# Attention, causal pooling and routed experts with cache updates

A Trainium2 kernel in raw Bass, and a series of changes to it. Each change is traced through the code, then its result is given.

The kernel runs one program per engine in a block and orders them with named semaphores, counted per tile, chunk, round or copy. Layer 0 does windowed attention over three groups and layer 1 does causal pooling. Each layer ends in a router and a loop over expert pairs whose round counts are read at run time from `rounds_i`. The residual `hT` stays in SBUF, and the matrix products go through eight PSUM tensors, `bank[0]` to `bank[7]`, which are reused from phase to phase. The shifted copies of the sample caches are cut into `pieces` and started from the sync and activation queues between other work, each adding 16 to `cache_copied`.

## The inputs

The reference program's inputs, by name, type and shape:

~~~text
x_prompt: float32 [1, 256, 1024]
x_sample: float32 [8, 1, 1024]
cache_kv_w128: float32 [1, 8, 128, 2, 16, 64]
cache_kv_w512: float32 [1, 8, 512, 2, 16, 64]
cache_kv_w2048: float32 [1, 8, 2048, 2, 16, 64]
state_pool: float32 [1, 8, 15, 1024]
w_qkv: float32 [1, 1024, 9216]
q_norm: float32 [1, 3, 64]
k_norm: float32 [1, 3, 64]
w_o: float32 [1, 1024, 1024]
rel_bias: float32 [32, 48]
attn_norm: float32 [1, 1024]
pool_norm: float32 [1, 1024]
pool_w: float32 [1, 4, 256, 256]
pool_b: float32 [1, 1024]
pool_scale: float32 [1, 1024]
ffn_norm: float32 [2, 1024]
router_group_w: float32 [2, 1024, 4]
router_group_b: float32 [2, 4]
router_expert_w: float32 [2, 1024, 16]
router_expert_b: float32 [2, 16]
w_gate: float32 [2, 16, 1024, 512]
w_up: float32 [2, 16, 1024, 512]
w_down: float32 [2, 16, 512, 1024]
~~~

## The kernel

This version passes the check below. Parts that the changes do not touch are left out, as marked.

~~~python
from contextlib import ExitStack
import concourse.bass as bass
from concourse import mybir
ALU = mybir.AluOpType
ACT = mybir.ActivationFunctionType
F32 = mybir.dt.float32
I32 = mybir.dt.int32
AX_X = mybir.AxisListType.X
ds = bass.ds
P = 128
DILATIONS = (1, 4, 16)
WINDOWS = (128, 512, 2048)
POOL_WINDOWS = (2, 4, 8, 16)
NEG = -1e30
RMS_EPS = 1e-6
class Chain:
    def __init__(self, eng, sem):
        self.eng, self.sem, self.base, self.k, self.i, self.per = eng, sem, 0, 0, 0, 0
    def __call__(self, instruction):
        instruction.then_inc(self.sem, 1)
        self.k += 1
        self.eng.wait_ge(self.sem, self.i * self.per + (self.base + self.k))
    def enter(self, i, per, first=0):
        self.base += self.k - first * per
        self.k, self.i, self.per = 0, i, per
    def leave(self, end):
        assert self.k == self.per, (self.k, self.per)
        self.base += end * self.per
        self.k, self.i, self.per = 0, 0, 0
def build(nc, x_prompt, x_sample, cache_w128, cache_w512, cache_w2048, state_pool, w_qkv, q_norm,
# ... lines 31 to 34 left out
    _, SEQ, D = x_prompt.shape
    NS = x_sample.shape[0]
    T = SEQ + NS
    KT = D // P
    G = len(WINDOWS)
    NB, GH = rel_bias.shape
    H = GH // G
    HD = D // H
    PAIRS = H // 2
    BH = NS * H
    NE = w_gate.shape[1]
    FT = w_gate.shape[3] // P
    NG = router_group_w.shape[2]
    EPG = NE // NG
    NR = NG + NE
    LAYERS = w_gate.shape[0]
    STATE = state_pool.shape[2]
    BV = 3 * P
    CW = 512
    SLOT = KT * CW
    TPC = CW // P
    NZ = 3 * KT
    NQK = 2 * KT
    CHUNKS = G * NZ // TPC
    caches = (cache_w128, cache_w512, cache_w2048)
    kv_p, kv_s = (kv128_p, kv512_p, kv2048_p), (kv128_s, kv512_s, kv2048_s)
    HALF = NS // 2
    CAP = 64
    NP = NE // 2
    MAX_ROUNDS = LAYERS * NP * -(-T // CAP)
    assert SEQ == 2 * P and BH == P and KT * P == D and LAYERS == 2 and NZ // TPC == 6
    v_dram = nc.dram_tensor("v_of_samples", [G, NS, D], F32, kind="Internal").ap()
    bias_dram = nc.dram_tensor("bias_by_distance", [H, G, BV], F32, kind="Internal").ap()
    with ExitStack() as ctx:
        def sb(name, shape):
            return ctx.enter_context(nc.sbuf_tensor(name, shape, F32))
        def sem(name):
            return ctx.enter_context(nc.semaphore(name))
# ... lines 73 to 82 left out
        NVEC = 6 * KT + 2 * G
# ... lines 84 to 98 left out
        rounds_i = ctx.enter_context(nc.sbuf_tensor("rounds_i", [1, LAYERS * (NP + 1)], I32))
        same_head = sb("same_head", [BH, H])
        def slot(s):
            if s < 4:
                return ring_lo[:, s * SLOT:(s + 1) * SLOT]
            return region_a[:, (s - 4) * SLOT:(s - 3) * SLOT]
        qk = region_a[:, 0:G * 2 * KT * T].rearrange("p (g w k t) -> p g w k t", g=G, w=2, k=KT)
        v_tok = region_a[:, G * 2 * KT * T:].rearrange("p (b g c) -> p b g c", b=2, g=G)
        def cut(start, shape, region=scratch):
            n = 1
            for s in shape:
                n *= s
            assert start + n <= region.shape[1], (start, n)
            names = "abcd"[:len(shape)]
            v = region[:, start:start + n]
            if len(shape) > 1:
                v = v.rearrange(f"p ({' '.join(names)}) -> p {' '.join(names)}",
                                **{c: s for c, s in zip(names, shape)})
            return v
# ... lines 118 to 164 left out
        PAD = POOL_WINDOWS[-1]
# ... lines 166 to 172 left out
        pool_tok = cut(A0 + 7328, (D,), region_a)
        ybuf = cut(A0 + 8352, (2, T), region_a)
        zs_tmp = cut(A0 + 8880, (2, NS), region_a)
        wide_ext = cut(A0 + 8896, (2, 2, PAD + SEQ), region_a)
        bank = [ctx.enter_context(nc.psum_tensor(f"bank{n}", [P, 512], F32)) for n in range(8)]
        spread_bank = [bank[n] for n in (2, 3, 6, 7)]
        z_bank = [bank[n] for n in (0, 1, 6, 7)]
        x_landed, ident_landed, vecs_landed = sem("x_landed"), sem("ident_landed"), sem("vecs_landed")
        tri_landed = sem("tri_landed")
        bias_parts_landed, consts_landed = sem("bias_parts_landed"), sem("consts_landed")
        cache_copied = sem("cache_copied")
        ring_full = [sem(f"ring_full{n}") for n in range(6)]
        dve_own, pool_own = sem("dve_own"), sem("pool_own")
        setup_done, vecs_turned, bias_made = sem("setup_done"), sem("vecs_turned"), sem("bias_made")
# ... lines 187 to 226 left out
        BIAS_BANK = (3, 4, 5)
        TILES = G * NZ
        def qk_count(tile):
            return tile // NZ * NQK + tile % NZ
        def tiles_until(count):
            return (count - 1) // NQK * NZ + (count - 1) % NQK + 1
        COPIES = {"first_chunks": 7, "chunk": (3, 3, 3), "last_chunks": 3, "sample_half": (2, 0), "head": (1, 2), "heads_end": 3,
                  "router_0": 7, "pair": (((1, 0, 0), (1, 0, 1)), ((1, 0, 1), (1, 0, 1))), "pool": 14}
        ATTN_G, POOL_G, FFN_G, POOL_B, POOL_S = 0, KT, (2 * KT, 3 * KT), 4 * KT, 5 * KT
        QK_G = 6 * KT
        N_CONSTS = 5 + 2 * LAYERS
        N_ROUTER = 2 * LAYERS
        SENT_PER_G = 4
        RING_KV = CHUNKS // 3
        RING_WO = RING_KV + 2
# ... lines 242 to 248 left out
        SLOTS = ((2, 3, 4), (5, 0, 1))
        FIRST_USES = (RING_WO + 1, RING_WO + 1, RING_WO, 0, 0, 0)
        def by_weight_row(v, n):
            return v.rearrange("t (p k) -> t k p", k=n)
        def norm_sums(pe, n):
            for k in range(KT):
                pe.wait_ge(squares_ready, n * KT + k + 1)
                last = nc.tensor.matmul(bank[7][:, 0:T], ones[:], sq[:, k, :], start=(k == 0), stop=(k == KT - 1))
            last.then_inc(sums_ready, 1)
        def norm_root(act_e, n, h_done, first, per_k=1):
            for k in range(KT):
                act_e.wait_ge(h_done, first + k * per_k)
                nc.scalar.activation(sq[:, k, :], hT[:, k, :], ACT.Square).then_inc(squares_ready, 1)
            act_e.wait_ge(sums_ready, n + 1)
            nc.scalar.activation(rstd[:, 0, :], bank[7][:, 0:T], ACT.Sqrt, bias=epsc[:, 0:1], scale=1.0 / D).then_inc(root_ready, 1)
        def norm_apply(dve, chain, n, gain):
            dve.wait_ge(root_ready, n + 1)
            chain(nc.vector.reciprocal(rstd[:, 1, :], rstd[:, 0, :]))
            for k in range(KT):
                nc.vector.scalar_tensor_tensor(out=uT[:, k, :], in0=hT[:, k, :], scalar=vecs[:, gain + k:gain + k + 1],
                                               in1=rstd[:, 1, :], op0=ALU.mult, op1=ALU.mult).then_inc(u_ready, 1)
        def all_rounds(eng, layer, one_round, pair_start=None, chain=None):
            eng.wait_ge(rounds_ready, layer + 1)
            with eng.Fori(0, NP) as p:
                first, end = (eng.value_load(rounds_i[0:1, ds(p + (layer * (NP + 1) + n), 1)], min_val=n, max_val=MAX_ROUNDS)
                              for n in range(2))
                if pair_start is not None:
                    chain.enter(p, 2)
                    pair_start(layer, p)
                with eng.Fori(first, end) as q:
                    one_round(q, p)
            if chain is not None:
                chain.leave(NP)
        def rounds_before(eng, layer, n=0):
            if layer == 0 and n == 0:
                return 0
            at = layer * (NP + 1) + (n if n else -1)
            return eng.value_load(rounds_i[0:1, at:at + 1], min_val=1, max_val=MAX_ROUNDS)
        PIECES = (1, 4, 16)
        moved = []
        for src, out, n in zip(caches, kv_s, PIECES):
            m = (src.shape[2] - 1) * 2 * D
            moved.append([v[0].rearrange("b l w h e -> b (l w h e)")[:, at:at + m].rearrange("b (n x y) -> b n x y", n=n, x=16)
                          for v, at in ((out, 0), (src, 2 * D))])
        pieces = [(g, b, n) for g in range(G) for b in range(NS) for n in range(PIECES[g])]
        ACT_PIECES = (7, 14)
        def move(eng, g, b, n):
            eng.dma_start(moved[g][0][b, n], moved[g][1][b, n]).then_inc(cache_copied, 16)
        @block.sync
        def _(sp):
            sp.dma_start(x_tok[:, 0:2, :], x_prompt[0].rearrange("(b p) c -> p b c", p=P)).then_inc(x_landed, 16)
            sp.dma_start(x_tok[0:NS, 2, :], x_sample[:, 0, :]).then_inc(x_landed, 16)
            moves_begun = []
            def move_next(count):
                for g, b, n in pieces[len(moves_begun):len(moves_begun) + count]:
                    move(sp, g, b, n)
                    moves_begun.append((g, b, n))
            for c in range(3):
                sp.dma_start(slot(c).rearrange("p (k n) -> p k n", k=KT), qkv_chunks[c]).then_inc(ring_full[c], 16)
            sp.wait_ge(bias_parts_landed, 32)
            move_next(5)
            sp.wait_ge(bias_stored, 16)
            move_next(COPIES["first_chunks"])
            for c in range(3, CHUNKS):
                sp.wait_ge(z_ready, (c - 2) * TPC)
                sp.dma_start(slot(c % 3).rearrange("p (k n) -> p k n", k=KT), qkv_chunks[c]).then_inc(ring_full[c % 3], 16)
                move_next(COPIES["chunk"][c % 3])
            def bias_load(h, b):
                sp.dma_start(bias_t[:, b], bass.AP(tensor=bias_dram.tensor, offset=h * (G * BV),
                                                   ap=[[1, P], [BV, G], [1, SEQ]])).then_inc(bias_landed[b], 16)
            for half in range(2):
                for g in range(G):
                    if half:
                        sp.wait_ge(pv_s_ready, g + 1)
                    else:
                        sp.wait_ge(z_ready, G * NZ - (2 - g) * TPC)
                    sp.dma_start(slot(g).rearrange("p (b c) -> p b c", b=HALF), v_strided[g][half]).then_inc(ring_full[g], 16)
                    if half == 0 and g < 2:
                        move_next(COPIES["last_chunks"])
# ... lines 328 to 337 left out
            def expert(e, odd, what):
                s = SLOTS[odd][what]
                sp.dma_start(slot(s).rearrange("p (k f) -> p k f", k=FT if what == 2 else KT), expert_w[what][e]).then_inc(ring_full[s], 16)
            expert(0, 0, 0)
            move_next(3)
            for h in range(4, H):
                sp.wait_ge(biased, h - 3)
                bias_load(h, h % 4)
                move_next(COPIES["head"][h % 2])
            move_next(COPIES["heads_end"])
            sp.wait_ge(biased, H)
            expert(0, 0, 1)
            sp.wait_ge(qk_staged, PAIRS)
            sp.wait_ge(v_staged, PAIRS)
            expert(0, 0, 2)
            expert(1, 1, 0)
            move_next(4)
            sp.wait_ge(wo_ready, KT)
            expert(1, 1, 1)
            expert(1, 1, 2)
            move_next(COPIES["router_0"])
            def next_pair(pair, rounds, copies):
                for what, used, per in ((0, gates_done, 1), (1, ups_done, 1), (2, y_half, 2)):
                    sp.wait_ge(used, rounds * per)
                    for odd in range(2):
                        expert(pair * 2 + odd, odd, what)
                    move_next(copies[what])
            def rounds_at(layer, p):
                at = layer * (NP + 1) + p
                return sp.value_load(rounds_i[0:1, at:at + 1], min_val=1, max_val=MAX_ROUNDS)
            sp.wait_ge(rounds_ready, 1)
            for p in range(1, NP + 1):
                next_pair(p, rounds_at(0, p), COPIES["pair"][0][p % 2])
            move_next(COPIES["pool"])
            sp.wait_ge(rounds_ready, 2)
            for p in range(1, NP):
                next_pair(p + NP, rounds_at(1, p), COPIES["pair"][1][p % 2])
            move_next(len(pieces) - sum(ACT_PIECES) - len(moves_begun))
            for b in range(3):
                sp.wait_ge(y_ready, 2 * (b + 1))
                if b < 2:
                    sp.dma_start(y_prompt[0, b * P:(b + 1) * P, :], y_tok[:, b, :]).then_inc(y_sent, 16)
                else:
                    sp.dma_start(y_sample[:, 0, :], y_tok[0:NS, b, :]).then_inc(y_sent, 16)
            sp.wait_ge(y_sent, 48)
            sp.wait_ge(cache_copied, 16 * len(pieces))
        @block.gpsimd
        def _(pool):
            pool.dma_start(pool_s[0, :, 0:STATE - 1, :].rearrange("b s c -> b (s c)"),
                           state_pool[0, :, 1:STATE, :].rearrange("b s c -> b (s c)")).then_inc(tokens_sent, 16)
            pool.dma_start(tri[:], c_tri).then_inc(tri_landed, 16)
            for g in range(G):
                def load_k(b):
                    pool.dma_start(slot(3)[:, b % 4 * D:(b % 4 + 1) * D], k_strided[g][b]).then_inc(k_landed[b % 4], 16)
                def spread_q(b):
                    at = 32 * (b // 3 + 1)
                    if b in (0, 2):
                        pool.wait_ge(zn_kept, g * NQK + (NQK if b else NQK - 1))
                    if b >= 1:
                        pool.wait_ge(q_spread, g * NS + b)
                    pool.wait_ge(bias_stored, 16)
                    nc.gpsimd.partition_broadcast(q_rep[b % 2][:, :], q_row[at:at + 1, b % 3, :], channels=P).then_inc(q_spread, 1)
# ... lines 400 to 433 left out
                pool.dma_start(kv_s[g][0, :, kv_s[g].shape[2] - 1].rearrange("b w h e -> b w (h e)"),
                               qkv_s[0:NS, 1:3, :]).then_inc(tokens_sent, 16)
            def stage_qk(pair, u):
                one = ds(pair, 1)
                for blk in range(2):
                    nc.gpsimd.tensor_copy(q_st[:, u, :, blk * P:(blk + 1) * P][:, :, ::-1],
                                          qk[:, :, 0, one, blk * P:(blk + 1) * P].rearrange("p g a t -> p (g a) t"))
                nc.gpsimd.tensor_copy(k_st[:, u], qk[:, :, 1, one, 0:SEQ].rearrange("p g a t -> p (g a) t")).then_inc(qk_staged, 1)
            def stage_v(pair, u):
                nc.gpsimd.tensor_copy(v_st[:, u].rearrange("p b (g c) -> p b g c", g=G),
                                      v_tok[:, :, :, ds(pair * P, P)]).then_inc(v_staged, 1)
            pool.wait_ge(tokens_sent, 16 * SENT_PER_G * G + 16)
            for pair in range(2):
# ... lines 447 to 457 left out
            def carry(place):
                return nc.gpsimd.tensor_tensor(small[:, place:place + 1], epsc[:, 0:1], epsc[:, 0:1], ALU.add)
            def pair_start(layer, p):
                e = p * 2
                chain(nc.gpsimd.tensor_copy(pair_at[:, 0], position[:, :, ds(e, 2)]))
                chain(nc.gpsimd.tensor_copy(pair_at[:, 1], gates[:, :, ds(e, 2)]))
                carry(56)
            def make_pick(i):
# ... lines 466 to 479 left out
                carry(58)
                nc.gpsimd.tensor_scalar(pair_at[:, 0], pair_at[:, 0], -float(CAP), None, ALU.add).then_inc(shifted, 1)
                pool.wait_ge(shifted, i + 1)
                carry(59)
            def pool_widest():
# ... lines 485 to 495 left out
                chain(nc.gpsimd.tensor_tensor(wide_ext[:, 1 - at, :, PAD:], wide_ext[:, at, :, PAD:],
                                              inv_count[:, gi:gi + 1, :].to_broadcast([P, 2, SEQ]), ALU.mult))
                nc.gpsimd.tensor_tensor(pool_z[:, 2 * gi:2 * gi + 2, 0:SEQ], wide_ext[:, 1 - at, :, PAD:], u2, ALU.subtract).then_inc(wide_pooled, 1)
            pool.wait_ge(consts_landed, 16 * N_CONSTS)
            carry(55).then_inc(place_made, 1)
# ... lines 501 to 506 left out
        def _(ac):
            dma = ac.dma_start
            dma(ident[:], c_ident).then_inc(ident_landed, 16)
            for at, v in ((ATTN_G, attn_norm[0]), (POOL_G, pool_norm[0]), (POOL_B, pool_b[0]), (POOL_S, pool_scale[0])):
                dma(vec_rows[at:at + KT, :], v.rearrange("(k p) -> k p", p=P)).then_inc(vecs_landed, 16)
# ... lines 512 to 531 left out
            for i in range(TILES + 4):
# ... lines 533 to 542 left out
                if i >= 4:
# ... lines 544 to 557 left out
                    if what == 2:
                        nc.scalar.activation(v_tok[:, :, g, at], src[:, 0:2 * P].rearrange("p (b c) -> p b c", b=2), ACT.Copy)
                    nc.scalar.activation(qkv_s[0:NS, what, at], src[0:NS, 2 * P:3 * P], ACT.Copy).then_inc(z_stored, 1)
            ac.wait_ge(s_rows_ready, 1)
            nc.scalar.activation(s_rows[:, :, :], s_rows[:, :, :], ACT.Exp, bias=small[:, 36:37],
# ... lines 563 to 565 left out
            ac.wait_ge(z_turned, G * NZ)
            dma(v_new[0:G * NS, :], v_dram.rearrange("g b c -> (g b) c")).then_inc(v_new_landed, 16)
            for layer in range(LAYERS):
                dma(wr[:, layer, :, 0:NG], router_group_w[layer].rearrange("(k p) g -> p k g", p=P)).then_inc(router_landed, 16)
# ... lines 570 to 599 left out
            ac.wait_ge(v_staged, PAIRS)
            dma(pw, pool_w[0].rearrange("g (k p) f -> p (g k) f", p=P)).then_inc(pool_landed, 16)
            for gi in range(4):
                dma(inv_count[:, gi, :], c_inv_count[gi:gi + 1, :].to_broadcast([P, SEQ])).then_inc(pool_landed, 16)
            dma(state[0:NS * STATE], state_pool[0].rearrange("b s c -> (b s) c")).then_inc(pool_landed, 16)
            dma(state_sum[0:NS * STATE], c_state_sum).then_inc(pool_landed, 16)
            for layer in range(LAYERS):
                if layer:
                    norm_root(ac, 2, layer_added, 1, per_k=0)
                    for piece in pieces[len(pieces) - ACT_PIECES[1]:]:
                        move(ac, *piece)
                    ac.wait_ge(pool_tok_ready, 1)
                    dma(pool_p[0, 0], pool_tok[0:STATE]).then_inc(pool_sent, 16)
                    dma(pool_s[0, :, STATE - 1, :], pool_tok[STATE:STATE + NS]).then_inc(pool_sent, 16)
                    norm_root(ac, 3, pool_y_added, 1)
                else:
                    norm_root(ac, 1, wo_added, 1)
                    for piece in pieces[len(pieces) - sum(ACT_PIECES):len(pieces) - ACT_PIECES[1]]:
                        move(ac, *piece)
                for b in range(3):
                    n = P if b < 2 else NS
                    for a in range(2):
                        ac.wait_ge(u_turned, 6 * layer + 2 * b + a + 1)
                        nc.scalar.activation(u_tok[0:n, b, a * 512:(a + 1) * 512], bank[2 * b + a][0:n, :], ACT.Copy).then_inc(u_tok_kept, 1)
                for which in range(2):
# ... lines 625 to 627 left out
                def keep_rows(i):
                    ac.wait_ge(gathered, i * 2 + 2)
                    nc.scalar.activation(u_rows[:, D // 2:], bank[1][:, :], ACT.Copy).then_inc(rows_act, 1)
                    ac.wait_ge(slots_turned, i * 2 + 2)
                    nc.scalar.activation(u_slots[:, KT // 2:, :], bank[1].rearrange("p (k n) -> p k n", n=P), ACT.Copy).then_inc(slots_act, 1)
                def keep_place(i):
                    ac.wait_ge(place_made, i + 2)
                    nc.scalar.activation(place, bank[0][:, 0:T], ACT.Copy).then_inc(place_ready, 1)
                def one_round(q, p):
                    ac.wait_ge(gates_done, q + 1)
                    nc.scalar.activation(silu, bank[2][:, :], ACT.Silu).then_inc(silu_ready, 1)
                    keep_rows(q + (layer + 1))
                    for a in range(2):
                        ac.wait_ge(y_half, q * 2 + (a + 1))
                        nc.scalar.activation(y_pair[:, a * 512:(a + 1) * 512], bank[4 + a][:, :], ACT.Copy).then_inc(y_copied, 1)
                    keep_place(q + (layer + 1))
# ... lines 644 to 650 left out
        def _(dve):
# ... lines 652 to 661 left out
            for k in range(KT):
                dve.wait_ge(x_turned, k + 1)
                vec.tensor_copy(hT[:, k, :], bank[k % 4][:, 0:T]).then_inc(h_filled, 1)
            dve.wait_ge(vecs_turned, 1)
            chain(vec.tensor_copy(vecs[:], bank[6][:, 0:NVEC]))
# ... lines 667 to 677 left out
            for i in range(TILES):
# ... lines 679 to 695 left out
                if b >= 0:
# ... lines 697 to 700 left out
                    vec.tensor_reduce(out=s_keys[:, g, b * H:(b + 1) * H], in_=k_tile.rearrange("p (h e) -> p h e", e=HD),
                                      axis=AX_X, op=ALU.add).then_inc(scored, 1)
            dve.wait_ge(z_turned, TILES)
            dve.wait_ge(zn_kept, G * NQK)
# ... lines 705 to 726 left out
            for t in range(2):
                src = bank[1][:, 0:G * BH].rearrange("p (x t h) -> p x t h", t=2, h=H)
                vec.tensor_copy(p_masked[:, t].rearrange("p g k -> p (g k)").rearrange("p (x t h) -> p x t h", t=2, h=H)[:, :, t, :], src[:, :, t, :])
            vec.tensor_copy(p_newT[0:G * NS], bank[2][0:G * NS, 0:BH]).then_inc(p_keys_ready, 1)
            dve.wait_ge(tokens_sent, 16 * SENT_PER_G * G + 16)
            dve.wait_ge(pv_s_ready, 2 * G)
# ... lines 733 to 774 left out
            for m in range(KT):
                dve.wait_ge(wo_ready, m + 1)
                vec.tensor_tensor(hT[:, m, :], bank[m % 2][:, 0:T], hT[:, m, :], ALU.add).then_inc(wo_added, 1)
            def wide(v, n):
                return v.to_broadcast([P, 3, n])
            def router(layer):
# ... lines 781 to 783 left out
                dve.wait_ge(logits_made, 2 * layer + 1)
                vec.tensor_scalar(logits_T[0:NR], bank[6][0:NR, 0:T], brow[:, layer:layer + 1], None, ALU.add).then_inc(logits_biased, 1)
                dve.wait_ge(logits_made, 2 * layer + 2)
                vec.tensor_copy(logits[:, 0:2, :], bank[7][:, 0:2 * NR].rearrange("p (t n) -> p t n", t=2))
# ... lines 788 to 801 left out
                chain(vec.tensor_tensor(r[5], r[5], r[4], ALU.add))
                def first_of_largest(src, top, out):
                    chain(vec.tensor_reduce(out=top, in_=src, axis=AX_X, op=ALU.max))
                    chain(vec.tensor_tensor(out, src, wide(top, NE), ALU.is_equal))
                    chain(vec.tensor_tensor(out, out, rk.to_broadcast([P, 3, NE]), ALU.mult))
                    chain(vec.tensor_reduce(out=r[3][:, :, 0:1], in_=out, axis=AX_X, op=ALU.max))
                    chain(vec.tensor_tensor(out, out, wide(r[3][:, :, 0:1], NE), ALU.is_equal))
# ... lines 809 to 818 left out
                chain(vec.tensor_tensor(r[15][:, :, 0:1], r[14][:, :, 0:1], r[12][:, :, 0:1], ALU.mult))
                vec.tensor_tensor(chosen, r[7], r[10], ALU.add).then_inc(chosen_ready, 1)
                chain(vec.tensor_tensor(r[7], r[7], wide(r[14][:, :, 0:1], NE), ALU.mult))
                chain(vec.tensor_tensor(r[10], r[10], wide(r[15][:, :, 0:1], NE), ALU.mult))
# ... lines 823 to 842 left out
            def keep_rows(i):
                dve.wait_ge(gathered, i * 2 + 1)
                vec.tensor_copy(u_rows[:, 0:D // 2], bank[0][:, :]).then_inc(rows_dve, 1)
            def keep_slots(i):
                dve.wait_ge(slots_turned, i * 2 + 1)
                vec.tensor_copy(u_slots[:, 0:KT // 2, :], bank[0].rearrange("p (k n) -> p k n", n=P)).then_inc(slots_dve, 1)
            def one_round(q, p, layer):
                dve.wait_ge(silu_ready, q + 1)
                dve.wait_ge(ups_done, q + 1)
                vec.tensor_tensor(hid_rows, bank[3][:, :], silu, ALU.mult).then_inc(hid_rows_ready, 1)
                keep_rows(q + (layer + 1))
                dve.wait_ge(hid_turned, q + 1)
                vec.tensor_copy(hid, bank[7].rearrange("p (f n) -> p f n", f=FT)).then_inc(hid_ready, 1)
                keep_slots(q + (layer + 1))
                for m in range(KT):
                    dve.wait_ge(spread, q * KT + (m + 1))
                    vec.tensor_tensor(hT[:, m, :], spread_bank[m % 4][:, 0:T], hT[:, m, :], ALU.add).then_inc(spread_added, 1)
            def experts(layer):
                i = rounds_before(dve, layer) + layer
                keep_rows(i)
                keep_slots(i)
                all_rounds(dve, layer, lambda q, p: one_round(q, p, layer))
                vec.memset(small[:, 62:63], 0.0).then_inc(layer_added, 1)
            norm_apply(dve, chain, 1, FFN_G[0])
            router(0)
            experts(0)
            norm_apply(dve, chain, 2, POOL_G)
            dve.wait_ge(u_ready, 3 * KT)
            dve.wait_ge(pool_landed, 16 * 7)
            chain(vec.memset(ext[:, :, :, 0:PAD], 0.0))
            for gi, win in enumerate(POOL_WINDOWS):
                if gi < len(POOL_WINDOWS) - 1:
                    u2 = uT[:, 2 * gi:2 * gi + 2, 0:SEQ]
                    vec.tensor_copy(ext[:, 0, :, PAD:PAD + 1], u2[:, :, 0:1])
                    chain(vec.tensor_tensor(ext[:, 0, :, PAD + 1:], u2[:, :, 1:], u2[:, :, 0:SEQ - 1], ALU.add))
# ... lines 878 to 885 left out
                    chain(vec.scalar_tensor_tensor(out=pool_z[:, 2 * gi:2 * gi + 2, few:SEQ], in0=ext[:, at, :, PAD + few:], scalar=1.0 / win,
                                                   in1=u2[:, :, few:], op0=ALU.mult, op1=ALU.subtract))
                if gi == 0:
                    dve.wait_ge(state_summed, 1)
                us = uT[:, 2 * gi:2 * gi + 2, SEQ:]
                chain(vec.tensor_tensor(zs_tmp, bank[0][:, 2 * gi * NS:(2 * gi + 2) * NS].rearrange("p (k b) -> p k b", k=2), us, ALU.add))
                vec.scalar_tensor_tensor(out=pool_z[:, 2 * gi:2 * gi + 2, SEQ:], in0=zs_tmp, scalar=1.0 / win, in1=us,
                                         op0=ALU.mult, op1=ALU.subtract).then_inc(pooled, 1)
                dve.wait_ge(pooled, gi + 1)
            for a in range(2):
                dve.wait_ge(pool_turned, a + 1)
                last = vec.tensor_copy(pool_tok[0:STATE + NS, a * 512:(a + 1) * 512], bank[3 + a][0:STATE + NS, :])
            last.then_inc(pool_tok_ready, 1)
            for m in range(KT):
                dve.wait_ge(pool_y_ready, m + 1)
                chain(vec.tensor_scalar(ybuf[:, m % 2, :], bank[1 + m % 2][:, 0:T], vecs[:, POOL_B + m:POOL_B + m + 1],
                                        vecs[:, POOL_S + m:POOL_S + m + 1], ALU.add, ALU.mult))
                vec.tensor_tensor(hT[:, m, :], hT[:, m, :], ybuf[:, m % 2, :], ALU.add).then_inc(pool_y_added, 1)
            norm_apply(dve, chain, 3, FFN_G[1])
            router(1)
            experts(1)
            for b in range(3):
                n = P if b < 2 else NS
                for a in range(2):
                    dve.wait_ge(y_turned, 2 * b + a + 1)
                    vec.tensor_copy(y_tok[0:n, b, a * 512:(a + 1) * 512], bank[2 * b + a][0:n, :]).then_inc(y_ready, 1)
        @block.tensor
        def _(pe):
# ... lines 914 to 917 left out
            for k in range(KT):
                if k >= 4:
                    pe.wait_ge(h_filled, k - 3)
                for b in range(2):
                    nc.tensor.transpose(bank[k % 4][:, b * P:(b + 1) * P], x_tok[:, b, k * P:(k + 1) * P], ident[:])
                nc.tensor.transpose(bank[k % 4][:, SEQ:T], x_tok[0:NS, 2, k * P:(k + 1) * P], ident[0:NS, 0:NS]).then_inc(x_turned, 1)
            norm_sums(pe, 0)
            pe.wait_ge(vecs_landed, 16 * (5 + 4 * G))
            nc.tensor.transpose(bank[6][:, 0:NVEC], vec_rows[:], ident[0:NVEC, 0:NVEC]).then_inc(vecs_turned, 1)
            pe.wait_ge(bias_parts_landed, 32)
            pe.wait_ge(root_ready, 1)
# ... lines 929 to 931 left out
            for i in range(TILES + 3):
# ... lines 933 to 948 left out
                if 1 <= i <= TILES and (i - 1) % NZ < NQK:
                    q = qk_count(i - 1)
                    pe.wait_ge(zsq_ready, q + 1)
                    if q >= 2:
                        pe.wait_ge(zroot_ready, q - 1)
                    mm(bank[2 + q % 2][:, 0:T], blockones[:], zsq[:, q % 2, :], start=True, stop=True).then_inc(zsum_ready, 1)
                if i >= 3:
                    n = i - 3
# ... lines 957 to 960 left out
                    if n % NZ >= KT:
                        for b in range(2):
                            nc.tensor.transpose(dst[:, b * P:(b + 1) * P], zn[:, n % 4, b * P:(b + 1) * P], ident[:])
                    nc.tensor.transpose(dst[0:NS, 2 * P:3 * P], zn[:, n % 4, SEQ:T], ident[:]).then_inc(z_turned, 1)
            pe.wait_ge(z_stored, TILES)
            pe.wait_ge(scored, G * NS)
            pe.wait_ge(consts_landed, 16 * N_CONSTS)
            for g in range(G):
# ... lines 969 to 972 left out
                mm(bank[0][:, at + P:at + P + 1], own_prod[:, g, :], ones[:, 0:1], start=False, stop=False)
                last = mm(bank[0][:, at:at + P], s_keys[:, g, :], ident[:], start=False, stop=True)
            last.then_inc(s_turned, 1)
            pe.wait_ge(p_ready, 1)
            for g in range(G):
                nc.tensor.transpose(bank[1][:, g * BH:(g + 1) * BH], s_rows[:, g, 0:P], ident[:])
            nc.tensor.transpose(bank[2][0:G * NS, 0:BH], p_newm.rearrange("p g b -> p (g b)"), ident[:]).then_inc(p_turned, 1)
            pe.wait_ge(p_keys_ready, 1)
            for half in range(2):
                for g in range(G):
                    pe.wait_ge(ring_full[g], 16 * (RING_KV + half + 1))
                    for a in range(2):
                        for b4 in range(HALF):
                            rows = slice(b4 * 2 * H, (b4 + 1) * 2 * H)
                            at = b4 * D + a * 512
                            last = mm(bank[3 + a][rows, :], p_masked[:, half, g, rows], slot(g)[:, at:at + 512],
                                      start=(half == 0 and g == 0), stop=(half == 1 and g == G - 1))
                    last.then_inc(pv_s_ready, 1)
                if half == 0:
                    pe.wait_ge(v_new_landed, 16)
                    for a in range(2):
                        for b4 in range(HALF):
                            rows = slice(b4 * 2 * H, (b4 + 1) * 2 * H)
                            mm(bank[3 + a][rows, :], p_newT[0:G * NS, rows], v_new[0:G * NS, a * 512:(a + 1) * 512], start=False, stop=False)
            pe.wait_ge(o_own_ready, 1)
            for j in range(KT):
                last = mm(bank[5][:, j * NS:(j + 1) * NS], o_own[:, j * P:(j + 1) * P], same_batch[:], start=True, stop=True)
            last.then_inc(o_made, 1)
            def step(i, s, live, behind):
                h = i * 4 + s
# ... lines 1003 to 1046 left out
            for m in range(KT):
                if m >= 2:
                    pe.wait_ge(wo_added, m - 1)
                for f in range(KT):
                    w = slot(f // 4).rearrange("p (k n) -> p k n", k=4)
                    last = mm(bank[m % 2][:, 0:T], w[:, f % 4, m * P:(m + 1) * P], oT[:, f, :], start=(f == 0), stop=(f == KT - 1))
                last.then_inc(wo_ready, 1)
            def router(layer, n_norm):
                pe.wait_ge(router_landed, 16 * N_ROUTER)
                for k in range(KT):
                    pe.wait_ge(u_ready, n_norm * KT + k + 1)
                    last = mm(bank[6][0:NR, 0:T], wr[:, layer, k, :], uT[:, k, :], start=(k == 0), stop=(k == KT - 1))
                last.then_inc(logits_made, 1)
                def turn_u(b):
                    n = P if b < 2 else NS
                    for k in range(KT):
                        last = nc.tensor.transpose(bank[2 * b + k // 4][0:n, k % 4 * P:(k % 4 + 1) * P], uT[:, k, b * P:b * P + n], ident[:])
                        if k % 4 == 3:
                            last.then_inc(u_turned, 1)
                turn_u(0)
                pe.wait_ge(logits_biased, layer + 1)
                for b in range(3):
                    n = P if b < 2 else NS
                    last = nc.tensor.transpose(bank[7][0:n, b * NR:(b + 1) * NR], logits_T[0:NR, b * P:b * P + n], ident[0:NR, 0:NR])
                last.then_inc(logits_made, 1)
                turn_u(1)
                turn_u(2)
                pe.wait_ge(tri_landed, 16)
                pe.wait_ge(chosen_ready, layer + 1)
                sizes = (P, P, NS)
                for b in range(3):
                    out = bank[6][0:sizes[b], 64 + b * NE:64 + (b + 1) * NE]
                    for a in range(b + 1):
                        w = tri if a == b else ones
                        mm(out, w[0:sizes[a], 0:sizes[b]], chosen[0:sizes[a], a, :], start=(a == 0), stop=(a == b))
                for a in range(3):
                    last = mm(bank[6][:, 128:128 + NE], ones[0:sizes[a], :], chosen[0:sizes[a], a, :], start=(a == 0), stop=(a == 2))
                last.then_inc(positions_made, 1)
                pe.wait_ge(u_tok_kept, 6 * layer + 6)
# ... lines 1086 to 1088 left out
            def gather(made):
                for a in range(2):
                    for b in range(3):
                        last = mm(bank[a][:, :], made[0:sizes[b], b, :], u_tok[0:sizes[b], b, a * 512:(a + 1) * 512],
                                  start=(b == 0), stop=(b == 2))
                    last.then_inc(gathered, 1)
            def turn_slots(i):
                pe.wait_ge(rows_dve, i + 1)
                pe.wait_ge(rows_act, i + 1)
                for a in range(2):
                    for k in range(4):
                        last = nc.tensor.transpose(bank[a][:, k * P:(k + 1) * P], by_weight_row(u_rows, KT)[:, 4 * a + k, :], ident[:])
                    last.then_inc(slots_turned, 1)
            def make_place(i):
                pe.wait_ge(slots_dve, i + 1)
                pe.wait_ge(gate_pick_ready, i + 1)
                for b in range(3):
                    last = mm(bank[0][:, b * P:b * P + sizes[b]], pick_gate[0:sizes[b], b, :], ident[0:sizes[b], 0:sizes[b]],
                              start=True, stop=True)
                last.then_inc(place_made, 1)
            def one_round(q, p, layer):
                def weights_there(s):
                    pe.wait_ge(ring_full[s], p * 16 + 16 * (layer * NP + FIRST_USES[s] + 1))
                def both_experts(out, lhs, w, k_tiles, columns):
                    for e in range(2):
                        weights_there(SLOTS[e][w])
                    for k in range(k_tiles):
                        for e in range(2):
                            rows = slice(e * CAP, (e + 1) * CAP)
                            last = mm(out[rows, :], lhs[:, k, rows], weights[e][w][:, k, columns], start=(k == 0), stop=(k == k_tiles - 1))
                    return last
                now, ahead = q + layer, q + (layer + 1)
                pe.wait_ge(slots_dve, now + 1)
                pe.wait_ge(slots_act, now + 1)
                both_experts(bank[2], u_slots, 0, KT, slice(0, FT * P)).then_inc(gates_done, 1)
                both_experts(bank[3], u_slots, 1, KT, slice(0, FT * P)).then_inc(ups_done, 1)
                pe.wait_ge(place_ready, now + 1)
                pe.wait_ge(pick_ready, ahead + 1)
# ... lines 1127 to 1133 left out
                for a in range(2):
                    both_experts(bank[4 + a], hid, 2, FT, slice(a * 512, (a + 1) * 512)).then_inc(y_half, 1)
                for m in range(KT):
                    if m % 4 == 0:
                        pe.wait_ge(y_copied, q * 2 + (m // 4 + 1))
                    if m >= 4:
                        pe.wait_ge(spread_added, q * KT + (m - 3))
                    mm(spread_bank[m % 4][:, 0:T], y_pair[:, m * P:(m + 1) * P], place, start=True, stop=True).then_inc(spread, 1)
                make_place(ahead)
                pe.wait_ge(spread_added, q * KT + 6)
            def experts(layer):
                i = rounds_before(pe, layer) + layer
                pe.wait_ge(first_pick_ready, layer + 1)
                gather(first_pick)
                pe.wait_ge(rounds_ready, layer + 1)
                bounds = [rounds_before(pe, layer)]
                for p in range(NP):
                    at = layer * (NP + 1) + p + 1
                    bounds.append(pe.value_load(rounds_i[0:1, at:at + 1], min_val=p + 1, max_val=MAX_ROUNDS))
                turn_slots(i)
                make_place(i)
                for p in range(NP):
                    with pe.Fori(bounds[p], bounds[p + 1]) as q:
                        one_round(q, p, layer)
                after = bounds[NP] + (layer + 1)
                pe.wait_ge(slots_act, after)
                pe.wait_ge(place_ready, after)
# ... lines 1161 to 1172 left out
                    last.then_inc(pool_turned, 1)
            for m in range(KT):
                gi, ft = m // 2, m % 2
                pe.wait_ge(pooled, gi + 1)
                if gi == len(POOL_WINDOWS) - 1:
                    pe.wait_ge(wide_pooled, 1)
                if m >= 2:
                    pe.wait_ge(pool_y_added, m - 1)
                for ct in range(2):
                    last = mm(bank[1 + m % 2][:, 0:T], pw[:, 2 * gi + ct, ft * P:(ft + 1) * P], pool_z[:, 2 * gi + ct, :], start=(ct == 0), stop=(ct == 1))
                last.then_inc(pool_y_ready, 1)
            norm_sums(pe, 3)
            router(1, 3)
            experts(1)
            pe.wait_ge(layer_added, LAYERS)
            for b in range(3):
# ... lines 1189 to 1193 left out
def constants():
# ... lines 1195 to 1198 left out
    def bucket(dist):
        df = np.maximum(dist, exact).astype(np.float32)
        large = exact + (np.log(df / np.float32(exact)) / np.float32(math.log(max_distance / exact))
                         * np.float32(n_buckets - exact)).astype(np.int32)
        return np.where(dist < exact, dist, np.minimum(large, n_buckets - 1))
# ... lines 1204 to 1214 left out
    rank = np.tile(np.concatenate([16 - np.arange(16), np.arange(64)]).astype(np.float32), (P, 1))
    rank = np.concatenate([rank, np.tile(np.eye(16, dtype=np.float32), (ns, 1))], 1)
# ... lines 1217 to 1225 left out
_INS = ['x_prompt', 'x_sample', 'cache_kv_w128', 'cache_kv_w512', 'cache_kv_w2048', 'state_pool', 'w_qkv', 'q_norm',
        'k_norm', 'w_o', 'rel_bias', 'attn_norm', 'pool_norm', 'pool_w', 'pool_b', 'pool_scale', 'ffn_norm',
        'router_group_w', 'router_group_b', 'router_expert_w', 'router_expert_b', 'w_gate', 'w_up', 'w_down']
_OUTS = [(1, 256, 1024), (8, 1, 1024), (1, 1, 128, 2, 16, 64), (1, 1, 256, 2, 16, 64), (1, 1, 256, 2, 16, 64),
         (1, 1, 15, 1024), (1, 8, 128, 2, 16, 64), (1, 8, 512, 2, 16, 64), (1, 8, 2048, 2, 16, 64), (1, 8, 15, 1024)]
def kernel(**inputs):
# ... lines 1232 to 1238 left out
    for name, a in given:
        arrays[f"in_{name}_dram"] = a
        args.append(nc.dram_tensor(f"in_{name}_dram", a.shape, _mybir.dt.from_np(a.dtype), kind="ExternalInput").ap())
    for i, shape in enumerate(_OUTS):
        args.append(nc.dram_tensor(f"out_{i}_dram", shape, _mybir.dt.float32, kind="ExternalOutput").ap())
# ... lines 1244 to 1247 left out
~~~

## The check

Each version is built for the chip and then run in the instruction-level simulator with its race detector on. The run must end, and the outputs must be finite and agree with the reference within bounds. A version can fail by a data race (a PSUM bank conflict among them), a semaphore race, a deadlock, NaN or inf, wrong values, a read of memory that it has not written, or a refusal by the build. The simulator fills memory that was never written with NaN and refuses most reads of bytes that still belong to an earlier tile.

## Change 1, to the kernel above

~~~diff
--- before.py
+++ after.py
@@ -231,7 +231,7 @@
         def tiles_until(count):
             return (count - 1) // NQK * NZ + (count - 1) % NQK + 1
         COPIES = {"first_chunks": 7, "chunk": (3, 3, 3), "last_chunks": 3, "sample_half": (2, 0), "head": (1, 2), "heads_end": 3,
-                  "router_0": 7, "pair": (((1, 0, 0), (1, 0, 1)), ((1, 0, 1), (1, 0, 1))), "pool": 14}
+                  "router_0": 14, "pair": (((1, 0, 0), (1, 0, 1)), ((1, 0, 1), (1, 0, 1))), "pool": 28}
         ATTN_G, POOL_G, FFN_G, POOL_B, POOL_S = 0, KT, (2 * KT, 3 * KT), 4 * KT, 5 * KT
         QK_G = 6 * KT
         N_CONSTS = 5 + 2 * LAYERS
@@ -298,10 +298,23 @@
         def _(sp):
             sp.dma_start(x_tok[:, 0:2, :], x_prompt[0].rearrange("(b p) c -> p b c", p=P)).then_inc(x_landed, 16)
             sp.dma_start(x_tok[0:NS, 2, :], x_sample[:, 0, :]).then_inc(x_landed, 16)
+            PIECES = (1, 4, 16)
+            moved = []
+            for src, out, n in zip(caches, kv_s, PIECES):
+                m = (src.shape[2] - 1) * 2 * D
+                moved.append([v[0].rearrange("b l w h e -> b (l w h e)")[:, at:at + m].rearrange("b (n x y) -> b n x y", n=n, x=16)
+                              for v, at in ((out, 0), (src, 2 * D))])
+            def move(g, b, n):
+                views = []
+                for v in moved[g]:
+                    v = v[b] if isinstance(b, int) else v[ds(b, 1)].rearrange("a n x y -> (a n) x y")
+                    views.append(v[n] if isinstance(n, int) else v[ds(n, 1)].rearrange("a x y -> (a x) y"))
+                sp.dma_start(views[0], views[1]).then_inc(cache_copied, 16)
+            pieces = [(g, b, n) for g in range(G) for b in range(NS) for n in range(PIECES[g])]
             moves_begun = []
             def move_next(count):
                 for g, b, n in pieces[len(moves_begun):len(moves_begun) + count]:
-                    move(sp, g, b, n)
+                    move(g, b, n)
                     moves_begun.append((g, b, n))
             for c in range(3):
                 sp.dma_start(slot(c).rearrange("p (k n) -> p k n", k=KT), qkv_chunks[c]).then_inc(ring_full[c], 16)
@@ -372,7 +385,7 @@
             sp.wait_ge(rounds_ready, 2)
             for p in range(1, NP):
                 next_pair(p + NP, rounds_at(1, p), COPIES["pair"][1][p % 2])
-            move_next(len(pieces) - sum(ACT_PIECES) - len(moves_begun))
+            move_next(len(pieces) - len(moves_begun))
             for b in range(3):
                 sp.wait_ge(y_ready, 2 * (b + 1))
                 if b < 2:
@@ -380,7 +393,7 @@
                 else:
                     sp.dma_start(y_sample[:, 0, :], y_tok[0:NS, b, :]).then_inc(y_sent, 16)
             sp.wait_ge(y_sent, 48)
-            sp.wait_ge(cache_copied, 16 * len(pieces))
+            sp.wait_ge(cache_copied, 16 * len(moves_begun))
         @block.gpsimd
         def _(pool):
             pool.dma_start(pool_s[0, :, 0:STATE - 1, :].rearrange("b s c -> b (s c)"),
@@ -606,16 +619,12 @@
             for layer in range(LAYERS):
                 if layer:
                     norm_root(ac, 2, layer_added, 1, per_k=0)
-                    for piece in pieces[len(pieces) - ACT_PIECES[1]:]:
-                        move(ac, *piece)
                     ac.wait_ge(pool_tok_ready, 1)
                     dma(pool_p[0, 0], pool_tok[0:STATE]).then_inc(pool_sent, 16)
                     dma(pool_s[0, :, STATE - 1, :], pool_tok[STATE:STATE + NS]).then_inc(pool_sent, 16)
                     norm_root(ac, 3, pool_y_added, 1)
                 else:
                     norm_root(ac, 1, wo_added, 1)
-                    for piece in pieces[len(pieces) - sum(ACT_PIECES):len(pieces) - ACT_PIECES[1]]:
-                        move(ac, *piece)
                 for b in range(3):
                     n = P if b < 2 else NS
                     for a in range(2):
~~~

The change starts every cache copy from the sync engine's queue through a local `move`, takes the copies off the activation queue, raises two `COPIES` counts and waits for `len(moves_begun)` pieces. Two things are to be checked: whether each entry of `pieces` is started exactly once with the views it had before, and whether the last `cache_copied` wait equals the sum of all increments.

`_OUTS` gives 8 samples, so `pieces` has 8 * (1 + 4 + 16) = 168 entries. `move_next` slices from `len(moves_begun)` and appends every triple it starts, so no index is taken twice. `move_next(len(pieces) - len(moves_begun))` then takes the list to 168, whatever the raised counts used up before it. The activation queue's two `move` loops are the lines deleted here, which leaves each entry one starter. Every `b` and `n` comes from `range`, so both `isinstance` tests choose plain indexing, and `v[b]` followed by `v[n]` is the view `moved[g][0][b, n]` named. A destination covers rows 0 to W - 2 of a sample; the row at `kv_s[g].shape[2] - 1`, which gpsimd sends, lies outside it.

Each started copy adds 16, so the increments sum to 16 * 168 = 2688. `len(moves_begun)` is read after the last `move_next`, when it is 168, so the wait value is also 2688. The wait equals the sum of all increments, and it is met only when every copy has landed.

Verdict: it passes the check.

Result: the version passed the check.

## Change 2, to the kernel above

~~~diff
--- before.py
+++ after.py
@@ -380,7 +380,7 @@
                 else:
                     sp.dma_start(y_sample[:, 0, :], y_tok[0:NS, b, :]).then_inc(y_sent, 16)
             sp.wait_ge(y_sent, 48)
-            sp.wait_ge(cache_copied, 16 * len(pieces))
+            sp.wait_ge(cache_copied, 16 * len(moves_begun))
         @block.gpsimd
         def _(pool):
             pool.dma_start(pool_s[0, :, 0:STATE - 1, :].rearrange("b s c -> b (s c)"),
~~~

The change sets the sync engine's closing wait on `cache_copied` to `16 * len(moves_begun)` in place of `16 * len(pieces)`. Two things are to be checked: whether `cache_copied` can reach the new value only after every copy that increments it has landed, and whether the pieces the activation queue starts through `move` are covered by a wait before the kernel ends.

`pieces` has 8 * (1 + 4 + 16) = 168 entries, and every copy adds 16 to `cache_copied`, so the increments sum to 2688. The sync engine appends only its own starts to `moves_begun`, and `move_next(len(pieces) - sum(ACT_PIECES) - len(moves_begun))` stops that list at 168 - 21 = 147. The new wait value is 16 * 147 = 2352. The activation queue's 21 copies go through `move` to the same semaphore. The Trainium skill's page on DMA bandwidth and descriptors says that when copies in flight share a semaphore, one copy's completions fill the count meant for another. Here 126 copies of the sync engine and 21 of the activation engine already give 2352, with 21 sync copies still unlanded.

`move` attaches only `.then_inc(cache_copied, 16)`, so this semaphore is what tells that an activation copy has landed. At 2352 the wait leaves 336 of the total out, and the missing 21 copies can come from either queue. The value does not say which writes are finished, so the wait is a semaphore race.

Verdict: it fails with a semaphore race.

Result: the version failed with a semaphore race.

~~~text
SemaphoreRace: SP (I-7630) waits for semaphore $106 cache_copied >= 2352, which can be met by Activation (I-1864) (incremented it to 1600), SP (I-244) (incremented it to 1616), Activation (I-1865) (incremented it to 1632), Activation (I-1866) (incremented it to 1648), Activation (I-1867) (incremented it to 1664), Activation (I-1868) (incremented it to 1680), Activation (I-1869) (incremented it to 1696), Activation (I-1870) (incremented it to 1712), SP (I-258) (incremented it to 1728), SP (I-267) (incremented it to 1744), SP (I-280) (incremented it to 1760), SP (I-301) (incremented it to 1776), SP (I-310) (incremented it to 1792), SP (I-323) (incremented it to 1808), SP (I-344) (incremented it to 1824), SP (I-353) (incremented it to 1840), SP (I-366) (incremented it to 1856), SP (I-387) (incremented it to 1872), SP (I-396) (incremented it to 1888), SP (I-409) (incremented it to 1904), SP (I-418) (incremented it to 1920), SP (I-419) (incremented it to 1936), SP (I-420) (incremented it to 1952), SP (I-421) (incremented it to 1968), SP (I-422) (incremented it to 1984), SP (I-423) (incremented it to 2000), SP (I-424) (incremented it to 2016), SP (I-425) (incremented it to 2032), SP (I-426) (incremented it to 2048), SP (I-427) (incremented it to 2064), SP (I-428) (incremented it to 208 [cut]
~~~

## Change 3, to the kernel above

~~~diff
--- before.py
+++ after.py
@@ -177,6 +177,7 @@
         bank = [ctx.enter_context(nc.psum_tensor(f"bank{n}", [P, 512], F32)) for n in range(8)]
         spread_bank = [bank[n] for n in (2, 3, 6, 7)]
         z_bank = [bank[n] for n in (0, 1, 6, 7)]
+        pool_bank = [bank[n] for n in (1, 2, 5, 6)]
         x_landed, ident_landed, vecs_landed = sem("x_landed"), sem("ident_landed"), sem("vecs_landed")
         tri_landed = sem("tri_landed")
         bias_parts_landed, consts_landed = sem("bias_parts_landed"), sem("consts_landed")
@@ -230,8 +231,8 @@
             return tile // NZ * NQK + tile % NZ
         def tiles_until(count):
             return (count - 1) // NQK * NZ + (count - 1) % NQK + 1
-        COPIES = {"first_chunks": 7, "chunk": (3, 3, 3), "last_chunks": 3, "sample_half": (2, 0), "head": (1, 2), "heads_end": 3,
-                  "router_0": 7, "pair": (((1, 0, 0), (1, 0, 1)), ((1, 0, 1), (1, 0, 1))), "pool": 14}
+        COPIES = {"first_chunks": 7, "chunk": (3, 3, 3), "last_chunks": 3, "sample_half": (2, 0), "head": (1, 2), "heads_end": 4,
+                  "router_0": 6, "pair": (((1, 0, 0), (1, 0, 1)), ((1, 0, 1), (1, 0, 1))), "pool": 10}
         ATTN_G, POOL_G, FFN_G, POOL_B, POOL_S = 0, KT, (2 * KT, 3 * KT), 4 * KT, 5 * KT
         QK_G = 6 * KT
         N_CONSTS = 5 + 2 * LAYERS
@@ -351,7 +352,7 @@
             sp.wait_ge(v_staged, PAIRS)
             expert(0, 0, 2)
             expert(1, 1, 0)
-            move_next(4)
+            move_next(5)
             sp.wait_ge(wo_ready, KT)
             expert(1, 1, 1)
             expert(1, 1, 2)
@@ -608,10 +609,10 @@
                     norm_root(ac, 2, layer_added, 1, per_k=0)
                     for piece in pieces[len(pieces) - ACT_PIECES[1]:]:
                         move(ac, *piece)
+                    norm_root(ac, 3, pool_y_added, 1)
                     ac.wait_ge(pool_tok_ready, 1)
                     dma(pool_p[0, 0], pool_tok[0:STATE]).then_inc(pool_sent, 16)
                     dma(pool_s[0, :, STATE - 1, :], pool_tok[STATE:STATE + NS]).then_inc(pool_sent, 16)
-                    norm_root(ac, 3, pool_y_added, 1)
                 else:
                     norm_root(ac, 1, wo_added, 1)
                     for piece in pieces[len(pieces) - sum(ACT_PIECES):len(pieces) - ACT_PIECES[1]]:
@@ -866,6 +867,12 @@
             norm_apply(dve, chain, 1, FFN_G[0])
             router(0)
             experts(0)
+            def add_pool_y(first, end):
+                for m in range(first, end):
+                    dve.wait_ge(pool_y_ready, m + 1)
+                    chain(vec.tensor_scalar(ybuf[:, m % 2, :], pool_bank[m % 4][:, 0:T], vecs[:, POOL_B + m:POOL_B + m + 1],
+                                            vecs[:, POOL_S + m:POOL_S + m + 1], ALU.add, ALU.mult))
+                    vec.tensor_tensor(hT[:, m, :], hT[:, m, :], ybuf[:, m % 2, :], ALU.add).then_inc(pool_y_added, 1)
             norm_apply(dve, chain, 2, POOL_G)
             dve.wait_ge(u_ready, 3 * KT)
             dve.wait_ge(pool_landed, 16 * 7)
@@ -892,15 +899,13 @@
                 vec.scalar_tensor_tensor(out=pool_z[:, 2 * gi:2 * gi + 2, SEQ:], in0=zs_tmp, scalar=1.0 / win, in1=us,
                                          op0=ALU.mult, op1=ALU.subtract).then_inc(pooled, 1)
                 dve.wait_ge(pooled, gi + 1)
+                if 1 <= gi <= 2:
+                    add_pool_y(2 * gi - 2, 2 * gi)
+            add_pool_y(4, 8)
             for a in range(2):
                 dve.wait_ge(pool_turned, a + 1)
                 last = vec.tensor_copy(pool_tok[0:STATE + NS, a * 512:(a + 1) * 512], bank[3 + a][0:STATE + NS, :])
             last.then_inc(pool_tok_ready, 1)
-            for m in range(KT):
-                dve.wait_ge(pool_y_ready, m + 1)
-                chain(vec.tensor_scalar(ybuf[:, m % 2, :], bank[1 + m % 2][:, 0:T], vecs[:, POOL_B + m:POOL_B + m + 1],
-                                        vecs[:, POOL_S + m:POOL_S + m + 1], ALU.add, ALU.mult))
-                vec.tensor_tensor(hT[:, m, :], hT[:, m, :], ybuf[:, m % 2, :], ALU.add).then_inc(pool_y_added, 1)
             norm_apply(dve, chain, 3, FFN_G[1])
             router(1)
             experts(1)
@@ -1051,8 +1056,12 @@
                     w = slot(f // 4).rearrange("p (k n) -> p k n", k=4)
                     last = mm(bank[m % 2][:, 0:T], w[:, f % 4, m * P:(m + 1) * P], oT[:, f, :], start=(f == 0), stop=(f == KT - 1))
                 last.then_inc(wo_ready, 1)
+            def keep_busy(out, products):
+                for _ in range(products):
+                    mm(out, ident[:], ones[:].rearrange("p (a n) -> p a n", a=1).to_broadcast([P, 2, P]), start=True, stop=True)
             def router(layer, n_norm):
                 pe.wait_ge(router_landed, 16 * N_ROUTER)
+                keep_busy(bank[5][:, 0:2 * P], 5)
                 for k in range(KT):
                     pe.wait_ge(u_ready, n_norm * KT + k + 1)
                     last = mm(bank[6][0:NR, 0:T], wr[:, layer, k, :], uT[:, k, :], start=(k == 0), stop=(k == KT - 1))
@@ -1072,6 +1081,7 @@
                 turn_u(1)
                 turn_u(2)
                 pe.wait_ge(tri_landed, 16)
+                keep_busy(bank[7][:, P:3 * P], 8)
                 pe.wait_ge(chosen_ready, layer + 1)
                 sizes = (P, P, NS)
                 for b in range(3):
@@ -1176,10 +1186,10 @@
                 pe.wait_ge(pooled, gi + 1)
                 if gi == len(POOL_WINDOWS) - 1:
                     pe.wait_ge(wide_pooled, 1)
-                if m >= 2:
-                    pe.wait_ge(pool_y_added, m - 1)
+                if m >= 4:
+                    pe.wait_ge(pool_y_added, m - 3)
                 for ct in range(2):
-                    last = mm(bank[1 + m % 2][:, 0:T], pw[:, 2 * gi + ct, ft * P:(ft + 1) * P], pool_z[:, 2 * gi + ct, :], start=(ct == 0), stop=(ct == 1))
+                    last = mm(pool_bank[m % 4][:, 0:T], pw[:, 2 * gi + ct, ft * P:(ft + 1) * P], pool_z[:, 2 * gi + ct, :], start=(ct == 0), stop=(ct == 1))
                 last.then_inc(pool_y_ready, 1)
             norm_sums(pe, 3)
             router(1, 3)
~~~

The change rotates the pool products over four banks, interleaves their addition with the pooling, adds `keep_busy` products to `router`, reorders the last `norm_root`, and shifts copy counts. Two things are to be checked: whether each `pool_bank` bank is free when its next product starts, and whether the vector engine has finished reading `bank[7]` before `keep_busy(bank[7][:, P:3 * P], 8)` writes there.

Product `m` goes to `pool_bank[m % 4]`, which last held product `m - 4`. `pe.wait_ge(pool_y_added, m - 3)` counts the additions 0 to `m - 4`, and each of them posts only after `chain` has seen the read of its bank finish. The vector engine posts additions 0 and 1 at `gi` 1, and 2 and 3 at `gi` 2, so these waits can be met and the rotation holds.

In `router` the tensor engine transposes the logits into `bank[7][0:n, b * NR:(b + 1) * NR]` and posts `logits_made`. That post releases the vector engine's `vec.tensor_copy(logits[:, 0:2, :], ...)`, which reads columns 0 to 2 * NR of `bank[7]`. The tensor engine goes on through `turn_u(1)`, `turn_u(2)` and `pe.wait_ge(tri_landed, 16)`, a load unrelated to this read, into eight products on columns 128 to 383 of the same bank, all partitions. Its wait for the vector engine, `chosen_ready`, stands after them. The columns differ, but the Trainium skill's PSUM page puts a collision at bank and quadrant. Write and read are unordered there, already in `router(0)`.

Verdict: it fails with a data race.

Result: the version failed with a data race.

~~~text
PsumBankConflict: PSUM bank conflict (core 0): DVE READ(bank7) and the earlier PE WRITE(bank7) both use PSUM bank 7, partitions 0-31, and nothing orders them: the earlier instruction is PE instruction #1403 and engine DVE is only synchronized with PE instructions through #1385. Two engines may not access one 2048-byte PSUM bank within the same 32-partition quadrant at the same time, reads included and whether or not their bytes overlap (here partitions 0-127 on PE and 0-127 on DVE): the bank is one single-ported RAM per partition and the hardware does not arbitrate. On trn2 the NEFF runs to completion and NRT reports TRAINIUM_NC_ERROR_TYPE_PSUM_COLLISION (NRT_EXEC_COMPLETED_WITH_ERR, code 1004), a colliding read can return corrupted data and a colliding Activation or DVE write is mostly dropped; measured for every pairing of a PE write, an Activation read or write and a DVE read or write in one block, clean across quadrants and across banks. Order the two with a semaphore wait, or put them on different banks. (neuron-cc's scheduler fences such pairs, in a pass concourse does not run; Tile serializes the accesses to each PSUM bank.)
[cut]
~~~

## Change 4, to the kernel above

~~~diff
--- before.py
+++ after.py
@@ -177,6 +177,7 @@
         bank = [ctx.enter_context(nc.psum_tensor(f"bank{n}", [P, 512], F32)) for n in range(8)]
         spread_bank = [bank[n] for n in (2, 3, 6, 7)]
         z_bank = [bank[n] for n in (0, 1, 6, 7)]
+        pool_bank = [bank[n] for n in (1, 2, 5, 6)]
         x_landed, ident_landed, vecs_landed = sem("x_landed"), sem("ident_landed"), sem("vecs_landed")
         tri_landed = sem("tri_landed")
         bias_parts_landed, consts_landed = sem("bias_parts_landed"), sem("consts_landed")
@@ -351,7 +352,7 @@
             sp.wait_ge(v_staged, PAIRS)
             expert(0, 0, 2)
             expert(1, 1, 0)
-            move_next(4)
+            move_next(5)
             sp.wait_ge(wo_ready, KT)
             expert(1, 1, 1)
             expert(1, 1, 2)
@@ -608,10 +609,10 @@
                     norm_root(ac, 2, layer_added, 1, per_k=0)
                     for piece in pieces[len(pieces) - ACT_PIECES[1]:]:
                         move(ac, *piece)
+                    norm_root(ac, 3, pool_y_added, 1)
                     ac.wait_ge(pool_tok_ready, 1)
                     dma(pool_p[0, 0], pool_tok[0:STATE]).then_inc(pool_sent, 16)
                     dma(pool_s[0, :, STATE - 1, :], pool_tok[STATE:STATE + NS]).then_inc(pool_sent, 16)
-                    norm_root(ac, 3, pool_y_added, 1)
                 else:
                     norm_root(ac, 1, wo_added, 1)
                     for piece in pieces[len(pieces) - sum(ACT_PIECES):len(pieces) - ACT_PIECES[1]]:
@@ -866,6 +867,12 @@
             norm_apply(dve, chain, 1, FFN_G[0])
             router(0)
             experts(0)
+            def add_pool_y(first, end):
+                for m in range(first, end):
+                    dve.wait_ge(pool_y_ready, m + 1)
+                    chain(vec.tensor_scalar(ybuf[:, m % 2, :], pool_bank[m % 4][:, 0:T], vecs[:, POOL_B + m:POOL_B + m + 1],
+                                            vecs[:, POOL_S + m:POOL_S + m + 1], ALU.add, ALU.mult))
+                    vec.tensor_tensor(hT[:, m, :], hT[:, m, :], ybuf[:, m % 2, :], ALU.add).then_inc(pool_y_added, 1)
             norm_apply(dve, chain, 2, POOL_G)
             dve.wait_ge(u_ready, 3 * KT)
             dve.wait_ge(pool_landed, 16 * 7)
@@ -892,15 +899,13 @@
                 vec.scalar_tensor_tensor(out=pool_z[:, 2 * gi:2 * gi + 2, SEQ:], in0=zs_tmp, scalar=1.0 / win, in1=us,
                                          op0=ALU.mult, op1=ALU.subtract).then_inc(pooled, 1)
                 dve.wait_ge(pooled, gi + 1)
+                if 1 <= gi <= 2:
+                    add_pool_y(2 * gi - 2, 2 * gi)
+            add_pool_y(4, 8)
             for a in range(2):
                 dve.wait_ge(pool_turned, a + 1)
                 last = vec.tensor_copy(pool_tok[0:STATE + NS, a * 512:(a + 1) * 512], bank[3 + a][0:STATE + NS, :])
             last.then_inc(pool_tok_ready, 1)
-            for m in range(KT):
-                dve.wait_ge(pool_y_ready, m + 1)
-                chain(vec.tensor_scalar(ybuf[:, m % 2, :], bank[1 + m % 2][:, 0:T], vecs[:, POOL_B + m:POOL_B + m + 1],
-                                        vecs[:, POOL_S + m:POOL_S + m + 1], ALU.add, ALU.mult))
-                vec.tensor_tensor(hT[:, m, :], hT[:, m, :], ybuf[:, m % 2, :], ALU.add).then_inc(pool_y_added, 1)
             norm_apply(dve, chain, 3, FFN_G[1])
             router(1)
             experts(1)
@@ -1051,8 +1056,12 @@
                     w = slot(f // 4).rearrange("p (k n) -> p k n", k=4)
                     last = mm(bank[m % 2][:, 0:T], w[:, f % 4, m * P:(m + 1) * P], oT[:, f, :], start=(f == 0), stop=(f == KT - 1))
                 last.then_inc(wo_ready, 1)
+            def keep_busy(out, products):
+                for _ in range(products):
+                    mm(out, ident[:], ones[:].rearrange("p (a n) -> p a n", a=1).to_broadcast([P, 2, P]), start=True, stop=True)
             def router(layer, n_norm):
                 pe.wait_ge(router_landed, 16 * N_ROUTER)
+                keep_busy(bank[5][:, 0:2 * P], 5)
                 for k in range(KT):
                     pe.wait_ge(u_ready, n_norm * KT + k + 1)
                     last = mm(bank[6][0:NR, 0:T], wr[:, layer, k, :], uT[:, k, :], start=(k == 0), stop=(k == KT - 1))
@@ -1072,6 +1081,7 @@
                 turn_u(1)
                 turn_u(2)
                 pe.wait_ge(tri_landed, 16)
+                keep_busy(bank[6][:, 0:2 * P], 8)
                 pe.wait_ge(chosen_ready, layer + 1)
                 sizes = (P, P, NS)
                 for b in range(3):
@@ -1176,10 +1186,10 @@
                 pe.wait_ge(pooled, gi + 1)
                 if gi == len(POOL_WINDOWS) - 1:
                     pe.wait_ge(wide_pooled, 1)
-                if m >= 2:
-                    pe.wait_ge(pool_y_added, m - 1)
+                if m >= 4:
+                    pe.wait_ge(pool_y_added, m - 3)
                 for ct in range(2):
-                    last = mm(bank[1 + m % 2][:, 0:T], pw[:, 2 * gi + ct, ft * P:(ft + 1) * P], pool_z[:, 2 * gi + ct, :], start=(ct == 0), stop=(ct == 1))
+                    last = mm(pool_bank[m % 4][:, 0:T], pw[:, 2 * gi + ct, ft * P:(ft + 1) * P], pool_z[:, 2 * gi + ct, :], start=(ct == 0), stop=(ct == 1))
                 last.then_inc(pool_y_ready, 1)
             norm_sums(pe, 3)
             router(1, 3)
~~~

The change rotates the pool products over `pool_bank`, interleaves `add_pool_y` with the pooling, adds `keep_busy` products to `router`, moves `norm_root` 3 ahead of the `pool_tok` transfers and starts one copy earlier. Two things are to be checked: whether `bank[6]` has no pending reader when `keep_busy` writes it, and whether the `pool_y_added` wait at `m - 3` protects each `pool_bank` bank.

`bank[6]` receives the logits at the start of `router`, and the vector engine reads them in the `tensor_scalar` that posts `logits_biased`. The tensor engine passes `pe.wait_ge(logits_biased, layer + 1)` before it transposes the logits into `bank[7]`, and `keep_busy` comes after that, so the reader of `bank[6]` is finished. The reader released meanwhile works on `bank[7]`. The position products that follow in `bank[6]` each open with `start=(a == 0)` and overwrite what `keep_busy` left; one engine writes both, in issue order.

Product `m` uses `pool_bank[m % 4]`, last used by product `m - 4`. The wait at `m - 3` counts additions 0 to `m - 4`, and `chain` completes each bank read before the addition that posts `pool_y_added`. Products 4 and 5 need counts 1 and 2, posted at `gi` 1; products 6 and 7 need 3 and 4, posted at `gi` 2. Those additions need products 0 to 3, which ask for `pooled` at 1 and 2 only, already posted. No wait closes a circle, and the rotation overwrites no bank early. In layer 1 the five `keep_busy` products on `bank[5]` stand behind `norm_sums(pe, 3)`, whose last square waits for all eight additions.

Verdict: it passes the check.

Result: the version passed the check.
